# A change to a kernel

A Trainium2 kernel in Tile. Each change is traced through the code before it is run; then its result is given, and at the end why.

## The inputs

From the reference program:

~~~python
D_MODEL = 1024
BATCH = 1
SEQ = 512
DEPTH = 4
DEC_BATCH = 8
DEC_SEQ = 1
PAST_LEN = 512
PAGE_SIZE = 128
N_MIXERS = 3
N_A = (DEPTH + 2) // 3
N_B = (DEPTH + 1) // 3
N_C = DEPTH // 3
NSA_HEADS = 16
NSA_KV_HEADS = 4
NSA_GROUP = NSA_HEADS // NSA_KV_HEADS
HEAD_DIM = D_MODEL // NSA_HEADS
Q_WIDTH = NSA_HEADS * HEAD_DIM
KV_WIDTH = NSA_KV_HEADS * HEAD_DIM
NSA_IN = Q_WIDTH + 6 * KV_WIDTH + 3 * NSA_HEADS
CMP_LEN = 32
CMP_STRIDE = 16
SLC_BLOCK = 64
TOP_N = 16
WINDOW = 512
Q_BLOCK = 128
FORCE_BONUS = 1e3
ATTN_SCALE = HEAD_DIM ** -0.5
NEG_INF = -1e30
GMLP_WIDTH = D_MODEL
GMLP_GROUPS = 8
GMLP_GROUP_DIM = GMLP_WIDTH // GMLP_GROUPS
GMLP_CHUNK = 128
HGRN_EXPAND = 128
HGRN_HEADS = D_MODEL // HGRN_EXPAND
HGRN_DK = HGRN_EXPAND
HGRN_DV = D_MODEL // HGRN_HEADS
HGRN_WIDTH = HGRN_HEADS * HGRN_DK
HGRN_CHUNK = 64
FFN_HIDDEN = ((8 * D_MODEL + 3 * 256 - 1) // (3 * 256)) * 256
DEEPNORM_ALPHA = (2 * DEPTH) ** 0.25
DEEPNORM_BETA = (8 * DEPTH) ** -0.25
~~~

The reference program's inputs, by name, type and shape:

~~~text
x_prompt: float32 [1, 512, 1024]
x_sample: float32 [8, 1, 1024]
cache_cmp_kv: float32 [2, 40, 128, 2, 4, 64]
cache_slc_kv: float32 [2, 40, 128, 2, 4, 64]
cache_win_kv: float32 [2, 8, 512, 2, 4, 64]
state_hgrn: float32 [1, 8, 8, 128, 128]
page_table: int32 [8, 4]
ln_gain: float32 [4, 2, 1024]
ln_bias: float32 [4, 2, 1024]
ffn_w_in: float32 [4, 1024, 5632]
ffn_w_out: float32 [4, 2816, 1024]
nsa_w_in: float32 [2, 1024, 2608]
nsa_b_gate: float32 [2, 48]
nsa_w_cmp: float32 [2, 2, 32, 64, 64]
nsa_pe_cmp: float32 [2, 2, 32, 64]
nsa_w_out: float32 [2, 1024, 1024]
gmlp_w_in: float32 [1, 1024, 2048]
gmlp_b_in: float32 [1, 2048]
gmlp_ln_v: float32 [1, 2, 1024]
gmlp_w_sp: float32 [1, 8, 128, 128]
gmlp_b_sp: float32 [1, 8, 128]
gmlp_w_out: float32 [1, 1024, 1024]
hgrn_w_in: float32 [1, 1024, 4096]
hgrn_lb_logits: float32 [4, 1024]
hgrn_norm_gain: float32 [1, 128]
hgrn_w_out: float32 [1, 1024, 1024]
~~~

## The kernel

This version passes the check below. Parts that the changes do not touch are left out, as marked.

~~~python
from contextlib import ExitStack
import concourse.bass as bass
import concourse.tile as tile
from concourse import mybir
from concourse._compat import with_exitstack
FT = mybir.dt.float32
FR = mybir.dt.float32r
I32 = mybir.dt.int32
AF = mybir.ActivationFunctionType
OP = mybir.AluOpType
AX = mybir.AxisListType
DEPTH = 4
TP, TS = 512, 8
T = TP + TS
HS = ((0, 256), (256, 520))
ALPHA = (2 * DEPTH) ** 0.25
EPS = 1e-5
CH = (8, 7, 7)
PLAIN = 3
NFF = sum(CH)
SLOTS = 39
WM, WV = 3, 0
HORD, HF, HW, BUILD, SW0, SWAIT, HRATE, EARLY = (0, 1, 2, 3), 6, 1, 3, 0, 8, 2, 6
LAG, PVLAG, DEFER = 2, 3, 1
RATE, RATE2, CRATE, STEPS = 4, 4, 1, 1
CWAIT, EWAIT, AHEAD, QWAIT = 8, 5, 5, 2
LN_EXP, SIGMOID, GELU, SILU = 6, 2, 10, 18
FACTORS = ("A11", "S2", "S1", "A12", "S3", "S4", "A22")
SUMS = {4: "S1", 5: "S2", 6: "S3"}
HALF = T // 2
def chain(*gs):
    for g in gs:
        yield from g
def alternate(*gs):
    live = list(gs)
    while live:
        for x in list(live):
            try:
                next(x)
                yield
            except StopIteration:
                live.remove(x)
def wait(n):
    for _ in range(n):
        yield
def step(g, n):
    for _ in range(n):
        next(g, None)
def run(g):
    for _ in g:
        pass
class Weights:
    def __init__(self, net):
        self.net, self.nc = net, net.nc
        self.items, self.raw, self.ready, self.sums = [], {}, {}, {}
        self.steps, self.pos = [], {}
        self.nd = self.n = 0
        self.rawn, self.ahead = 3, 5
        self.sub = (None, None)
    def plan(self, aps):
        i0 = len(self.items)
        for ap in aps:
            i = len(self.items)
            self.items.append((ap,))
            for p in range(-(-ap.shape[1] // 512)):
                self.add((i, p), lambda i=i, p=p: self.part(i, p))
        return list(range(i0, len(self.items)))
    def plan_pairs(self, pairs):
        i0 = len(self.items)
        for n, pair in enumerate(pairs):
            i = len(self.items)
            self.items.append(pair)
            for q, name in enumerate(FACTORS):
                early = SUMS.get(q) if n + 1 < len(pairs) else None
                def step(i=i, q=q, name=name, early=early, first=n == 0):
                    if q == 0:
                        for x in ("S1", "S2", "S3", "S4") if first else ("S4",):
                            self.sum(i, x)
                    self.factor(i, name)
                    if early:
                        self.sum(i + 1, early)
                self.add((i, name), step)
        return list(range(i0, len(self.items)))
    def add(self, key, f):
        self.pos[key] = len(self.steps)
        self.steps.append((key, f))
    def dma(self):
        ts = []
        for ap in self.items[self.nd]:
            t = self.net.flat(FT)
            self.nc.sync.dma_start(t[:, :ap.shape[1]], ap)
            ts.append(t)
        self.raw[self.nd] = ts
        self.nd += 1
    def taken(self, i):
        while self.nd <= i:
            self.dma()
        return self.raw[i]
    def split(self, key, src, eng):
        n = src.shape[1]
        t = self.net.flat(FR)
        h, l = t[:, :n], t[:, 512:512 + n]
        self.nc.scalar.copy(h, src)
        (eng or self.nc.vector).tensor_sub(l, src, h.bitcast(FT))
        self.ready[key] = h, l
    def part(self, i, p):
        n = self.items[i][0].shape[1]
        self.split((i, p), self.taken(i)[0][:, 512 * p:min(n, 512 * p + 512)], self.sub[p])
    def quarter(self, i, r, c):
        return self.taken(i)[r][:, 512 * c:512 * c + 512]
    def sum(self, i, name):
        q = lambda r, c: self.quarter(i, r - 1, c - 1)
        t = self.sums[i, name] = self.net.fsum()
        g = self.nc.gpsimd
        if name == "S1":
            g.tensor_add(t, q(2, 1), q(2, 2))
        elif name == "S2":
            g.tensor_sub(t, self.sums[i, "S1"], q(1, 1))
        elif name == "S3":
            g.tensor_sub(t, q(1, 1), q(2, 1))
        else:
            g.tensor_sub(t, q(1, 2), self.sums[i, "S2"])
    def factor(self, i, name):
        if name[0] == "A":
            src = self.quarter(i, int(name[1]) - 1, int(name[2]) - 1)
        else:
            src = self.sums.pop((i, name))
        self.split((i, name), src, None)
    def need(self, *key):
        lim = min(len(self.steps), self.pos[key] + 1 + self.ahead)
        while self.n < lim:
            self.steps[self.n][1]()
            self.n += 1
        last = self.steps[lim - 1][0][0]
        while self.nd < len(self.items) and self.nd <= last + self.rawn:
            if sum(len(x) for x in self.items[last + 1:self.nd + 1]) > self.rawn:
                break
            self.dma()
        return self.ready[key]
class Split:
    def __init__(self, net):
        self.net, self.h, self.l = net, {}, {}
        self.pend = {}
    def pair(self, j):
        if j not in self.h:
            self.h[j], self.l[j] = self.net.slot(FR), self.net.slot(FR)
        return self.h[j], self.l[j]
    def put(self, k, c0, c1, src):
        h, l = self.pair(k // 2)
        self.net.split(h[:, k % 2, c0:c1], l[:, k % 2, c0:c1], src)
    def put2(self, j, c0, c1, src):
        h, l = self.pair(j)
        self.net.split(h[:, :, c0:c1], l[:, :, c0:c1], src)
    def get(self, k, c0, c1):
        for i in (c0, -k):
            if i in self.pend:
                run(self.pend.pop(i))
        return self.h[k // 2][:, k % 2, c0:c1], self.l[k // 2][:, k % 2, c0:c1]
class Net:
    def __init__(self, ctx, tc, a):
        self.tc, self.nc, self.a = tc, tc.nc, a
        self.cp = ctx.enter_context(tc.tile_pool(name="cp", bufs=1))
        self.gp = ctx.enter_context(tc.tile_pool(name="gp", bufs=SLOTS))
        self.sm = ctx.enter_context(tc.tile_pool(name="sm", bufs=2))
        self.rp = self.sm
        self.pp = ctx.enter_context(tc.tile_pool(name="pp", bufs=8, space=bass.MemoryType.PSUM))
        self.W = Weights(self)
        self.x = self.cp.tile([128, 8, T], FT, name="x")
        self.X = Split(self)
        self.par = []
        self.tab, self.regs, self.later, self.bound = None, {}, [], None
    def ps(self):
        return self.pp.tile([128, 512], FT, name="ps", tag="ps")
    def slot(self, dt=FT):
        return self.gp.tile([128, 2, 528], dt, name="g", tag="g")
    def flat(self, dt=FT):
        return self.slot(dt).rearrange("p a b -> p (a b)")
    def small(self, name, n, bufs=1, dt=FT):
        return self.sm.tile([128, n], dt, name=name, tag=name, bufs=bufs)
    def row(self):
        return self.rp.tile([128, 264], FT, name="row", tag="row", bufs=8)
    def setup(self):
# ... lines 183 to 190 left out
        self.ones = self.cp.tile([128, 128], FT, name="ones")
        nc.gpsimd.memset(self.ones, 1.0 / 1024)
        self.ones8 = self.cp.tile([128, 128], FT, name="ones8")
        nc.gpsimd.memset(self.ones8, 1.0 / 128)
        self.eps = self.cp.tile([128, 1], FT, name="eps")
        nc.gpsimd.memset(self.eps, EPS)
        self.ident = self.cp.tile([128, 128], FT, name="ident")
        nc.scalar.dma_start(self.ident, a["ident"])
        gb = self.cp.tile([128, 9, 2, 8], FT, name="lngb")
        nc.scalar.dma_start(gb, a["ln_gb"])
        self.gb = gb
        self.gn = self.cp.tile([128, 9, 8], FT, name="lngn")
        nc.gpsimd.tensor_scalar(self.gn, gb[:, :, 0, :], -0.5, None, op0=OP.mult)
        self.ptt = self.cp.tile([1, 32], I32, name="ptt")
        nc.scalar.dma_start(self.ptt, a["page_table"].rearrange("a b -> (a b)")[None, :])
        for j in range(4):
            self.X.put2(j, 0, c, self.xpair(j, 0, c))
        def rest():
            for j in range(4):
                self.X.put2(j, c, T, self.xpair(j, c, T))
                yield
        self.X.pend[c] = self.spawn(rest(), 0.5)
    def split(self, h, l, src):
        self.nc.scalar.copy(h, src)
        self.nc.vector.tensor_sub(l, src, h.bitcast(FT))
    def spawn(self, g, rate=1.0):
        self.par.append([g, rate, 0.0])
        return g
    def flush(self):
        while self.later:
            self.later.pop(0)()
    def tick(self):
        self.flush()
        for x in list(self.par):
            x[2] += x[1]
            while x[2] >= 1:
                x[2] -= 1
                try:
                    next(x[0])
                except StopIteration:
                    self.par.remove(x)
                    break
    def drain(self):
        while self.par:
            self.tick()
    def mm(self, unit, nk, R, half, ks=None, p=None):
        nc = self.nc
        c0, c1 = HS[half]
# ... lines 239 to 241 left out
        for k in ks or range(nk):
            H, L = self.W.need(unit, k // 4)
            s = slice(k % 4 * 128, k % 4 * 128 + 128)
            a, b = R.get(k, c0, c1)
            nc.tensor.matmul(p[:, :n], H[:, s], a, start=k == 0, stop=False)
            nc.tensor.matmul(p[:, :n], L[:, s], a, start=False, stop=False)
            nc.tensor.matmul(p[:, :n], H[:, s], b, start=False, stop=k == nk - 1)
            if k % 2:
                self.tick()
        return p
    @staticmethod
    def order(n, first, last):
        o = [(i, 0) for i in range(first)] + [(i, 1) for i in range(first)]
        for i in range(first, n - last):
            o += [(i, 0), (i, 1)]
        return o + [(i, 0) for i in range(n - last, n)] + [(i, 1) for i in range(n - last, n)]
    def ln(self, cols, li, sums, pair, X=None, out=None, direct=False):
        nc = self.nc
        late = []
        def rest():
            l, x, h = late.pop(0)
            nc.vector.tensor_sub(l, x, h.bitcast(FT))
        c0, c1 = cols
        n = c1 - c0
        yield from wait(WM)
        pm = self.ps()
        nc.tensor.matmul(pm[:, :n], self.ones, sums[:, :n], start=True, stop=True)
        yield
        q, sq = [], []
        for j in range(4):
            xs = pair(j, c0, c1)
            if j % 2 == 0:
                sq.append(self.flat()[:, :4 * n].rearrange("p (b t) -> p b t", b=4))
            nc.vector.tensor_sub(xs, xs, pm[:, None, :n].to_broadcast([128, 2, n]))
            nc.scalar.activation(sq[-1][:, 2 * (j % 2):2 * (j % 2) + 2], xs, AF.Square)
            if j % 2:
                yield
        for j in range(2):
            if direct:
                q += [sq[j][:, i] for i in range(4)]
            else:
                q.append(self.row()[:, :n])
                nc.vector.tensor_reduce(q[-1], sq[j].rearrange("p b t -> p t b"), op=OP.add, axis=AX.X)
            yield
        yield from wait(WV)
        pv = self.ps()
        for i, r in enumerate(q):
            nc.tensor.matmul(pv[:, :n], self.ones, r, start=i == 0, stop=i == len(q) - 1)
        y = self.row()[:, :n]
        yield
# ... lines 292 to 294 left out
        for j in range(4):
            xs = pair(j, c0, c1)
            nc.vector.tensor_mul(xs, xs, y[:, None, :].to_broadcast([128, 2, n]))
            hl = X.pair(j) if X is not None else None
            for k in (0, 1):
                g, b = (t[:, li, 2 * j + k:2 * j + k + 1] for t in (self.gn, self.gb[:, :, 1]))
                if X is not None:
                    nc.scalar.activation(hl[0][:, k, c0:c1], xs[:, k], AF.Identity, scale=g, bias=b)
                if X is None and k == 0:
                    nc.scalar.activation(xs[:, k], xs[:, k], AF.Identity, scale=g, bias=b)
                else:
                    nc.gpsimd.tensor_scalar(xs[:, k], xs[:, k], g, b, op0=OP.mult, op1=OP.add)
            if X is not None:
                late.append((hl[1][:, :, c0:c1], xs, hl[0][:, :, c0:c1]))
            elif out is not None:
                out(j, c0, c1, xs)
            if len(late) > 1:
                rest()
            yield
        while late:
            rest()
            yield
    def table(self, i):
        nc = self.nc
        if self.tab != i:
            self.tab = i
            nc.scalar.add_instruction(mybir.InstLoadActFuncSet(
                act_func_set_id=i, name=nc.get_next_instruction_name(), engine=mybir.EngineType.Activation))
    def guess(self, ys, vs):
        self.table(LN_EXP)
        for y, v in zip(ys, vs):
            self.nc.scalar.activation(y, v, AF.Ln, bias=self.eps[:, 0:1])
        for y in ys:
            self.nc.scalar.activation(y, y, AF.Exp, scale=-0.5)
    def newton(self, ys, vs):
        nc = self.nc
        ws = [self.row()[:, :y.shape[1]] for y in ys]
        for w, y, v in zip(ws, ys, vs):
            nc.vector.scalar_tensor_tensor(w, v, EPS, y, op0=OP.add, op1=OP.mult)
        for w, y in zip(ws, ys):
            nc.vector.tensor_mul(w, w, y)
        for w, y in zip(ws, ys):
            nc.vector.scalar_tensor_tensor(y, w, -3.0, y, op0=OP.add, op1=OP.mult)
    def xpair(self, j, c0, c1):
        return self.x[:, 2 * j:2 * j + 2, c0:c1]
    def add_sum(self, sums, m, blk, prev, n):
        s = sums[:, :n]
        if m == 1:
            self.nc.gpsimd.tensor_add(s, prev, blk)
        elif m > 1:
            (self.nc.vector if m == 7 else self.nc.gpsimd).tensor_add(s, s, blk)
    def out_proj(self, units, nk, R, scale, li, first=0, last=7, final=False, early=0):
        nc = self.nc
        X = Split(self)
        out = None
        if final:
            out = lambda j, c0, c1, xs: nc.sync.dma_start(self.a["yT"][:, 2 * j:2 * j + 2, c0:c1], xs)
        if li is not None:
            sums = [self.row() for h in range(2)]
        order = self.order(8, first, min(last, 8 - first) if li is not None else 0)
        ps = [self.mm(units[m], nk, R, h, range(nk - 1)) for m, h in order[:early]]
        for i, (m, h) in enumerate(order):
            p = self.mm(units[m], nk, R, h, [nk - 1], ps[i]) if i < early else self.mm(units[m], nk, R, h)
            c0, c1 = HS[h]
            n = c1 - c0
            xs = self.x[:, m, c0:c1]
            if scale is not None:
                nc.vector.scalar_tensor_tensor(xs, xs, scale, p[:, :n], op0=OP.mult, op1=OP.add)
            else:
                nc.vector.tensor_add(xs, xs, p[:, :n])
            if li is not None:
                self.add_sum(sums[h], m, xs, self.x[:, 0, c0:c1], n)
                if m == 7:
                    X.pend[c0] = self.spawn(self.ln((c0, c1), li, sums[h], self.xpair, None if final else X, out,
                                                    final and h == 1))
        if li is not None:
            self.X = X
    def plan_ffn(self, layer):
        a = self.a
        u, j0 = [], 0
        f = lambda ap: ap.rearrange("p k c -> p (k c)")
        for c, n in enumerate(CH):
            pairs = [tuple(f(a["ffn_in"][layer, j, s]) for s in range(2)) for j in range(j0, j0 + n)]
            m = PLAIN if c == 0 else 0
            u.append((self.W.plan([x for pair in pairs[:m] for x in pair]), self.W.plan_pairs(pairs[m:])))
            u.append(self.W.plan([f(a["ffn_out"][layer, m, :, j0:j0 + n]) for m in range(8)]))
            j0 += n
        return u
    def fsum(self):
        return self.fp.tile([128, HALF * 2], FT, name="fsum", tag="fsum", bufs=5)[:, :512]
    def right(self, X, B):
        nc = self.nc
        x = lambda r, c, j: self.x[:, 4 * r - 4 + 2 * j:4 * r - 2 + 2 * j, HALF * (c - 1):HALF * c]
        for n in ("T1", "T2", "T3", "T4"):
            B[n] = [self.flat(FR)[:, :4 * HALF].rearrange("p (k t) -> p k t", k=4) for _ in range(2)]
        for j in range(2):
            t = {}
            for n, o, p, q in (("T1", nc.vector, x(1, 2, j), x(1, 1, j)), ("T2", nc.vector, x(2, 2, j), "T1"),
                               ("T3", nc.gpsimd, x(2, 2, j), x(1, 2, j)), ("T4", nc.gpsimd, "T2", x(2, 1, j))):
                t[n] = self.fp.tile([128, HALF * 2], FT, name="fsum", tag="fsum", bufs=5).rearrange(
                    "p (k t) -> p k t", k=2)
                o.tensor_sub(t[n], t.get(p, p) if isinstance(p, str) else p, t[q] if isinstance(q, str) else q)
                self.split(B[n][0][:, 2 * j:2 * j + 2], B[n][1][:, 2 * j:2 * j + 2], t[n])
                yield
        for r, c in ((1, 1), (2, 1), (2, 2)):
            B[f"B{r}{c}"] = r, c
    def factor(self, X, B, name, k):
        if name[0] == "T":
            return B[name][0][:, k], B[name][1][:, k]
        r, c = int(name[1]), int(name[2])
        k += 4 * r - 4
        s = slice(HALF * (c - 1), HALF * c)
        return X.h[k // 2][:, k % 2, s], X.l[k // 2][:, k % 2, s]
    def prod(self, u, left, X, B, name, p, start=True):
        nc = self.nc
        H, L = self.W.need(u, left)
        p = p[:, :HALF]
        for k in range(4):
            s = slice(k * 128, k * 128 + 128)
            a, b = self.factor(X, B, name, k)
            nc.tensor.matmul(p, H[:, s], a, start=start and k == 0, stop=False, skip_group_check=True)
            nc.tensor.matmul(p, L[:, s], a, start=False, stop=False, skip_group_check=True)
            nc.tensor.matmul(p, H[:, s], b, start=False, stop=k == 3, skip_group_check=True)
            if k % 2:
                self.tick()
    def frow(self):
        return self.fp.tile([128, HALF], FT, name="frow", tag="frow", bufs=7)
    def gated(self, u, X, B, out, last):
        nc = self.nc
        a, b, c, d = (None,) * 4
        prod = lambda left, right, p, start=True: self.prod(u, left, X, B, right, p, start)
        a = self.ps()
        prod("A11", "B11", a)
        s1, u2, s5, g0, u3, c21 = [self.frow() for _ in range(6)]
        nc.scalar.copy(s1, a[:, :HALF])
        out()
        b = self.ps()
        prod("S2", "T2", b)
        nc.vector.tensor_add(u2, s1, b[:, :HALF])
        c = self.ps()
        prod("S1", "T1", c)
        nc.scalar.copy(s5, c[:, :HALF])
        prod("A12", "B21", a, False)
        self.table(SILU)
        nc.scalar.activation(g0, a[:, :HALF], AF.Silu)
        prod("S3", "T3", b, False)
        nc.vector.tensor_add(u3, s1, b[:, :HALF])
        nc.gpsimd.tensor_add(s5, s5, u3)
        prod("S4", "B22", c, False)
        nc.vector.tensor_add(u2, u2, c[:, :HALF])
        self.table(SILU)
        nc.scalar.activation(u2, u2, AF.Silu)
        nc.gpsimd.tensor_mul(u2, u2, s5)
        d = self.ps()
        prod("A22", "T4", d)
        nc.vector.tensor_sub(c21, u3, d[:, :HALF])
        (nc.vector if last else nc.gpsimd).tensor_mul(g0, g0, c21)
        return u2, g0
    def ffn(self, layer, u):
        nc = self.nc
        X = self.X
        if layer == 1:
            self.spawn(self.bounds())
        with self.tc.tile_pool(name="fp", bufs=1) as self.fp:
            self.ffn_body(layer, u, X)
    def ffn_body(self, layer, u, X):
        nc = self.nc
        B = {}
        right = None
        for c, n in enumerate(CH):
            hid = Split(self)
            plain, pairs = u[2 * c]
            m = len(plain) // 2
            for j, h in self.order(m, m, 0):
                c0, c1 = HS[h]
                w = c1 - c0
                pg = self.mm(plain[2 * j], 8, X, h)
                if h == 1 and right is None:
                    right = self.spawn(self.right(X, B), 1)
                pu = self.mm(plain[2 * j + 1], 8, X, h)
                g = self.row()[:, :w]
                self.table(SILU)
                nc.scalar.activation(g, pg[:, :w], AF.Silu)
                nc.vector.tensor_mul(g, g, pu[:, :w])
                hid.put(j, c0, c1, g)
            if right is not None:
                run(right)
            late = []
            def out():
                while late:
                    late.pop(0)()
            for j, pair in enumerate(pairs):
                last = j == len(pairs) - 1
                y1, y0 = self.gated(pair, X, B, out, last)
                late.append(lambda j=m + j, y=y1: hid.put(j, HALF, T, y))
                late.append(lambda j=m + j, y=y0: hid.put(j, 0, HALF, y))
            out()
            end = c == len(CH) - 1
            self.out_proj(u[2 * c + 1], n, hid, ALPHA if c == 0 else None, 2 * layer + 1 if end else None,
                          final=end and layer == DEPTH - 1)
    def plan_gmlp(self, layer):
        a = self.a
        f = lambda ap: ap.rearrange("p k c -> p (k c)")
        self.gm = {}
        return (self.W.plan([f(a["gmlp_in"][m]) for m in list(range(8, 16)) + list(range(8))]),
                self.W.plan([f(a["gmlp_out"][m]) for m in range(8)]))
    def gmlp(self, layer, plan):
        nc, a = self.nc, self.a
        u_in, u_out = plan
        X = self.X
        bin_ = self.small("gbin", 16)
        nc.scalar.dma_start(bin_, a["gmlp_bin"])
        wT = self.flat()[:, :1024].rearrange("p (h t) -> p h t", h=8)
        nc.scalar.dma_start(wT, a["gmlp_spT"])
        bsp = self.flat()[:, :1024].rearrange("p (h t) -> p h t", h=8)
        nc.scalar.dma_start(bsp, a["gmlp_bsp"].to_broadcast([128, 8, 128]))
        w00 = self.small("w00", 8)
        nc.scalar.dma_start(w00, a["gmlp_sp00"].to_broadcast([128, 8]))
        nc.gpsimd.affine_select(wT, wT, pattern=[[0, 8], [1, 128]], base=0, channel_multiplier=-1,
                                compare_op=OP.is_ge, fill=0.0)
        V = [self.slot() for _ in range(4)]
        U = [self.slot() for _ in range(4)]
        O = Split(self)
        sums = [self.row() for h in range(2)]
        def vout(j, c0, c1, xs):
            if c1 == T:
                nc.sync.dma_start(a["gv"][:, 2 * j:2 * j + 2, :], xs[:, :, TP - c0:T - c0])
        vpair = lambda j, c0, c1: V[j][:, :, c0:c1]
        norms = []
        for m, h in self.order(8, 6, 2):
            c0, c1 = HS[h]
            p = self.mm(u_in[m], 8, X, h)
            vs = V[m // 2][:, m % 2, c0:c1]
            self.table(GELU)
            nc.scalar.activation(vs, p[:, :c1 - c0], AF.Gelu, bias=bin_[:, 8 + m:9 + m])
            self.add_sum(sums[h], m, vs, V[0][:, 0, c0:c1], c1 - c0)
            if m == 7:
                norms.append(self.spawn(self.ln(HS[h], 8, sums[h], vpair, out=vout)))
        ready = set()
        def spatial():
# ... lines 535 to 537 left out
            for g in range(9):
                if g < 8:
# ... lines 540 to 547 left out
                    nc.vector.tensor_scalar(w[:, 512:520], v[:, 512:520], w00[:, g:g + 1], bsp[:, g, 0:1],
                                            op0=OP.mult, op1=OP.add)
                    ws[g] = vt, w
                    yield
                if g > 0:
                    vt, w = ws[g - 1]
                    pm = self.ps()
                    for c in range(4):
                        s = slice(c * 128, c * 128 + 128)
                        nc.tensor.matmul(pm[:, s], vt[:, s], wT[:, g - 1, :], start=True, stop=True)
                    nc.vector.tensor_add(w[:, :512].rearrange("p (c t) -> p c t", c=4),
                                         pm.rearrange("p (c t) -> p c t", c=4),
                                         bsp[:, None, g - 1, :].to_broadcast([128, 4, 128]))
                    while g - 1 not in ready:
                        yield
                    us = U[(g - 1) // 2][:, (g - 1) % 2, :520]
                    nc.vector.tensor_mul(us, us, w)
                    O.put(g - 1, 0, T, us)
                    yield
        for m, h in self.order(8, 0, 0):
            c0, c1 = HS[h]
            p = self.mm(u_in[8 + m], 8, X, h)
            self.table(GELU)
            nc.scalar.activation(U[m // 2][:, m % 2, c0:c1], p[:, :c1 - c0], AF.Gelu, bias=bin_[:, m:m + 1])
            if h == 1:
                ready.add(m)
            if m == 2 and h == 0:
                sp = self.spawn(spatial())
        run(sp)
        self.out_proj(u_out, 8, O, ALPHA, 2 * layer)
    def plan_hgrn(self, layer):
        a = self.a
        f = lambda ap: ap.rearrange("p k c -> p (k c)")
        return (self.W.plan([f(a["hgrn_in"][8 * b + h]) for h in range(8) for b in HORD]),
                self.W.plan([f(a["hgrn_out"][m]) for m in range(8)]))
    def bounds(self):
        nc, a = self.nc, self.a
        lg = self.small("hlg", 32).rearrange("p (l h) -> p l h", l=4)
        nc.scalar.dma_start(lg, a["hgrn_lb"])
        ht = self.small("hlt", 32).rearrange("p (l h) -> p l h", l=4)
        lb, oml = ht[:, 0], ht[:, 1]
        gain = self.small("hgain", 2)
        nc.scalar.dma_start(gain[:, 0:1], a["hgrn_gain"])
        t = ht[:, 2]
        yield from wait(40)
        nc.vector.tensor_scalar(gain[:, 1:2], gain[:, 0:1], -0.5, None, op0=OP.mult)
        nc.vector.tensor_max(t, lg[:, 0], lg[:, 1])
        nc.vector.tensor_max(t, t, lg[:, 2])
        nc.vector.tensor_max(t, t, lg[:, 3])
        nc.vector.tensor_sub(lg, lg, t[:, None, :].to_broadcast([128, 4, 8]))
        self.table(LN_EXP)
        nc.scalar.activation(lg, lg, AF.Exp)
        nc.vector.tensor_add(lb, lg[:, 1], lg[:, 2])
        nc.vector.tensor_add(t, lg[:, 0], lg[:, 3])
        nc.vector.tensor_add(t, t, lb)
        nc.vector.reciprocal(t, t)
        nc.vector.tensor_mul(lb, lb, t)
        nc.vector.tensor_scalar(oml, lb, -1.0, 1.0, op0=OP.mult, op1=OP.add)
        self.bound = ht, gain
    def hgrn(self, layer, plan):
        nc, a = self.nc, self.a
        u_in, u_out = plan
        X = self.X
# ... lines 611 to 620 left out
        attn, qs = self.slot(), self.small("hqs", 104)
        nc.gpsimd.memset(attn, 0.0)
        nc.gpsimd.memset(qs, 0.0)
        zero = self.flat()
        nc.gpsimd.memset(zero, 0.0)
        vd, kT = self.flat(FR), self.small("hkt", 256, dt=FR)
        nc.gpsimd.tensor_copy(vd, zero)
        nc.gpsimd.tensor_copy(kT, zero[:, :256])
        vd = vd[:, :1024].rearrange("p (b t) -> p b t", b=8)
        O = Split(self)
        c4 = lambda ap: ap.rearrange("p (c t) -> p c t", c=4)
        sl = lambda c: slice(c * 128, c * 128 + 128)
        def sample(h, QK, FV, G, S0):
            yield from wait(SW0)
            pt = self.ps()
            nc.tensor.transpose(pt[:8, :128], QK[:, 1, 512:520], self.ident)
            nc.tensor.transpose(pt[:8, 128:256], FV[:, 1, 512:520], self.ident)
            nc.gpsimd.tensor_mul(S0, S0, FV[:, 0, 512:520, None].to_broadcast([128, 8, 128]))
            yield
            nc.scalar.copy(kT[:8], pt[:8, :256])
# ... lines 641 to 644 left out
            for r, s in ((64, 0), (32, 64), (0, 0)):
                nc.gpsimd.tensor_mul(vd[r:r + 8], m8[s:s + 8, :, None].to_broadcast([8, 8, 128]),
                                     kT[s:s + 8, None, 128:].bitcast(FT).to_broadcast([8, 8, 128]))
            yield from wait(SWAIT)
            for i in range(2):
                pp = self.ps()
                nc.tensor.matmul(pp, kT[:, :128], vd[:, 4 * i:4 * i + 4, :], start=True, stop=True)
                nc.vector.tensor_add(S0[:, 4 * i:4 * i + 4], S0[:, 4 * i:4 * i + 4], c4(pp))
                yield
# ... lines 654 to 656 left out
            for b in range(8):
                nc.tensor.matmul(ps[:, b:b + 96], S0[:, b], qs[:, b:b + 96], start=True, stop=True)
            yield
            nc.scalar.copy(G[:, 1, 512:520], ps[:, :8])
        def head(h, QK, FV, G, smp):
            f, v, sg, o = FV[:, 0], FV[:, 1], G[:, 0], G[:, 1]
            at = c4(attn[:, h % 2, :512])
            ZB = self.slot()
            B, off = [f[:, :512]], 0
            cur, P = {0: QK}, {}
            def build(i):
# ... lines 668 to 675 left out
                def halves(t, o0, s0):
                    ap = t[:, 0]
                    return bass.AP(tensor=ap.tensor, offset=ap.offset + o0,
                                   ap=[ap.ap[0], [s0, 2], [2 * w, n], [1, w]])
# ... lines 680 to 684 left out
                nc.vector.tensor_mul(nB, b[:, 0], b[:, 1])
                B.append(nB)
                return n
            def odd(ap, i):
                if i == 0:
                    return ap.rearrange("p c (n w) -> p c n w", n=1)
                return ap.rearrange("p c (n b w) -> p c n b w", b=2, w=2 ** (i - 1))[:, :, :, 1]
            def level(i):
                p = P[i] = self.ps()
                qk = cur[i]
                for c in range(4):
                    nc.tensor.matmul(p[:, sl(c)], qk[:, 1, sl(c)], qk[:, 0, sl(c)], start=True, stop=True)
            def put(i):
                out = odd(at, i)
                m = odd(mask[:, i:i + 1, :], i)[:, 0, None].to_broadcast(list(out.shape))
                nc.vector.copy_predicated(out, m, odd(c4(P.pop(i)), i))
            yield from wait(HW)
            for i in range(1, BUILD):
                off += build(i)
                yield
            for i in range(8):
# ... lines 706 to 708 left out
                if i > 1:
                    put(i - 2)
                    cur.pop(i - 2)
                yield
            put(6)
            qk = cur[8]
            pv, pk = self.ps(), self.ps()
# ... lines 716 to 719 left out
            yield
            put(7)
            VK = self.slot()
            vt, kt = VK[:, 0], VK[:, 1]
# ... lines 724 to 727 left out
            for c in range(4):
                nc.tensor.matmul(pz[:, sl(c)], kt[:, sl(c)], vt[:, sl(c)], start=True, stop=True)
            yield
            Z = c4(ZB[:, 0, :512])
            nc.vector.tensor_copy(Z[:, 0], pz[:, :128])
            for c in range(1, 4):
                nc.vector.scalar_tensor_tensor(Z[:, c], Z[:, c - 1], B[-1][:, c:c + 1], pz[:, sl(c)],
                                               op0=OP.mult, op1=OP.add)
            nc.sync.dma_start(a["hp"][h], Z[:, 3])
            yield from wait(3)
# ... lines 738 to 800 left out
    def plan_nsa(self, layer):
        a, j = self.a, layer // 3
        f = lambda ap: ap.rearrange("p k c -> p (k c)")
        return (self.W.plan([f(a["nsa_in"][j, m]) for m in range(21)]),
                self.W.plan([f(a["nsa_out"][j, m]) for m in range(8)]))
    def page(self, i, dst, src):
        if i not in self.regs:
            self.regs[i] = self.nc.sync.value_load(self.ptt[0:1, i:i + 1], min_val=0, max_val=src.shape[0] - 1)
        self.nc.sync.dma_start(dst, src[bass.DynSlice(self.regs[i], 1)])
    def nsa(self, layer, plan):
# ... lines 811 to 813 left out
        X = self.X
        self.W.rawn, self.W.ahead = 2, 3
        sm = self.sm
        ctx = ExitStack()
        self.sm = ctx.enter_context(self.tc.tile_pool(name="np", bufs=2))
# ... lines 819 to 827 left out
        WC = [self.flat()[:, :1024].rearrange("p (l c) -> p l c", l=8) for _ in range(2)]
        kcS = self.sm.tile([128, 2, 2, 9, 32], FT, name="kcS", tag="kcS", bufs=1)
# ... lines 830 to 836 left out
        VC = KV[:, 512:1024].rearrange("p (g c) -> p g c", g=4)
        KN = self.sm.tile([128, 2, 2, 2, 8], FT, name="KN", tag="KN", bufs=1)
        Qd = self.sm.tile([128, 2, 8, 16], FT, name="Qd", tag="Qd", bufs=1)
        nc.gpsimd.memset(Qd, 0.0)
        gt = self.sm.tile([128, 4, 48], FT, name="gt", tag="gt", bufs=1)
# ... lines 842 to 844 left out
        Q, K, V, F = {}, {}, {}, {}
        SG = self.slot()
        sg = SG[:, 0]
        def gates():
# ... lines 849 to 851 left out
            M = SG[:48, 1, :128].rearrange("p (b h) -> p b h", b=8)
# ... lines 853 to 876 left out
        def compress():
            yield from wait(12)
            cm = self.sm.tile([128, 17, 128], FT, name="cm", tag="cm", bufs=1)
# ... lines 880 to 897 left out
            for g in range(4):
                r, o = g % 2 * 64, 64 - g % 2 * 64
                kc = kcS[r:r + 64, 0, g // 2, 8, :31]
                H, L = KV[:, 64 * g:64 * g + 31], KV[:, 64 * g + 32:64 * g + 63]
# ... lines 902 to 915 left out
            for b in range(8):
                cm = self.sm.tile([128, 17, 128], FT, name="cm", tag="cm", bufs=1)
# ... lines 918 to 923 left out
        def attend():
            D, pv, due = {}, [], []
            def defer(f):
                due.append([DEFER, f])
            def flush():
                for x in list(due):
                    if x[0] == 0:
                        x[1]()
                        due.remove(x)
                    x[0] -= 1
            def values(g):
                V[g] = self.slot(FR)
                for br in (1, 2):
                    p = self.ps()
                    kf = F.pop((g, br))
                    for b in range(4):
                        nc.tensor.transpose(p[:, b * 128:b * 128 + 128], kf[:, b * 128:b * 128 + 128], self.ident)
                    v = c4(V[g][:, br - 1, :512])
                    nc.scalar.copy(v[:, :, :64], c4(p)[:, :, 64:])
                    defer(lambda p=p, v=v: nc.vector.tensor_sub(v[:, :, 64:], c4(p)[:, :, 64:], v[:, :, :64].bitcast(FT)))
                    yield
            def scores_cmp(g, qb):
# ... lines 946 to 953 left out
                P = self.slot()
# ... lines 955 to 972 left out
            def scores(g, qb, br):
# ... lines 974 to 978 left out
                for i in range(4):
# ... lines 980 to 983 left out
                    P = Ps[i // 2][:, i % 2, :n]
# ... lines 985 to 992 left out
                for i in range(4):
                    P = Ps[i // 2][:, i % 2, :n]
# ... lines 995 to 1001 left out
            def mix(g, qb, br):
# ... lines 1003 to 1013 left out
                for kb in range(qb + 1):
# ... lines 1015 to 1018 left out
                    PT = self.slot(FR)
# ... lines 1020 to 1022 left out
                    yield from products(PVLAG)
            def products(lag):
                while len(pv) > lag:
                    v, PT, start, stop, g, qb = pv.pop(0)
                    if start:
                        D["o"] = self.ps()
                    o = D["o"]
                    for s in range(2):
                        nc.tensor.matmul(o, v, PT[:, s, :512], start=start and s == 0, stop=stop and s == 1)
                    if lag == 0:
                        yield
                    if stop:
                        yield
                        t = self.flat()[:64, :512]
                        nc.scalar.copy(t, o[64:])
                        w = lambda ap, e: ap.rearrange("p (i e t) -> p i e t", i=2, e=2)[:, :, e]
                        for e in range(2):
                            nc.vector.tensor_add(oT[g][64 * e:64 * e + 64, :, qb * 128:qb * 128 + 128],
                                                 w(o[:64], e), w(t, e))
                        if (g, qb) == (3, 1):
                            done.add("half")
                yield
            late = []
            for g, qb, br in [(g, qb, br) for g in range(4) for qb in range(4) for br in range(3)]:
# ... lines 1047 to 1055 left out
                for _ in alternate(cur[0], chain(*cur[1:])):
                    flush()
                    yield
            for m in late + [wait(DEFER), products(0)]:
                for _ in m:
                    flush()
                    yield
        def sample():
# ... lines 1064 to 1067 left out
            O = self.ps()
            first = [True]
            def acc(out, l, r, stop=False):
                nc.tensor.matmul(out, l, r, start=first[0], stop=stop)
                first[0] = False
            def soft(P, n, br):
                st = self.small("sst", 4, bufs=2)
                nc.vector.tensor_reduce(st[:, 0:1], P[:, :n], op=OP.min, axis=AX.X)
                yield
                self.table(LN_EXP)
                nc.scalar.activation(P[:, :n], P[:, :n], AF.Exp, bias=st[:, 0:1], scale=-1.0, accum_out=st[:, 1:2])
                yield
                nc.vector.reciprocal(st[:, 1:2], st[:, 1:2])
                nc.vector.tensor_mul(st[:, 1:2], st[:, 1:2], g3[:, br:br + 1])
                nc.vector.tensor_scalar(P[:, :n], P[:, :n], st[:, 1:2], None, op0=OP.mult)
                yield
# ... lines 1084 to 1097 left out
            def begin(br):
                S = self.ps()
# ... lines 1100 to 1114 left out
                PP = self.slot()
# ... lines 1116 to 1128 left out
            def end(br):
                P, w = D.pop(br)
                values = rows(br, 1)
                PT = self.flat()[:, :1024].rearrange("p (n b c) -> p n b c", n=4, b=8)
# ... lines 1133 to 1153 left out
            def comp():
                S = self.ps()
# ... lines 1156 to 1163 left out
                PP, VT = self.slot(), self.slot()
# ... lines 1165 to 1182 left out
            def comp_end():
                VT = D.pop(0)
                for n in range(2):
                    acc(O[:, :256], VT[:, 1, n * 128:n * 128 + 128], VT[:, 0, n * 256:n * 256 + 256], stop=n == 1)
                yield
            D = {}
# ... lines 1189 to 1210 left out
        def evac(m, h, p):
# ... lines 1212 to 1222 left out
            if u < 3:
# ... lines 1224 to 1235 left out
                if u:
                    H, L = K[g, u][:, 0], K[g, u][:, 1]
                    s = slice(c0, c0 + pn)
                    nc.scalar.copy(H[:64, s], p[:64, :pn])
                    def rest():
                        nc.vector.tensor_copy(H[64:, s], p[:64, :pn])
                        nc.vector.tensor_sub(L[:64, s], kf[:64, s], H[:64, s].bitcast(FT))
                        nc.vector.tensor_sub(L[64:, s], kf[:64, s], H[:64, s].bitcast(FT))
                        if h == 1:
                            for kv in range(2):
                                nc.vector.tensor_copy(KN[r:r + 64, u - 1, kv, g // 2],
                                                      kf[64 * kv:64 * kv + 64, 512:520])
# ... lines 1248 to 1256 left out
                def rest():
                    for e in range(2):
                        nc.vector.scalar_tensor_tensor(q[side(1 - e), e, c0:c0 + pn], p[side(e), :pn], -0.125,
                                                       q[side(e), e, c0:c0 + pn].bitcast(FT),
                                                       op0=OP.mult, op1=OP.subtract)
                        if h == 1:
                            nc.vector.tensor_scalar(Qd[r:r + 64, g // 2, :, 4 * g + 2 * i + e],
                                                    p[side(e), TP - c0:T - c0], -0.125, None, op0=OP.mult)
                    if h == 1 and i == 1:
                        done.add(g)
# ... lines 1267 to 1283 left out
        O = Split(self)
        def put(half):
            c0, c1 = HS[half]
            for g in range(4):
                O.put2(g, c0, c1, oT[g][:, :, c0:c1])
            yield
        run(put(0))
        O.pend[HS[1][0]] = self.spawn(chain(alternate(att, fill), put(1)), RATE2)
        self.W.rawn, self.W.ahead = 2, 3
        self.out_proj(u_out, 8, O, ALPHA, 2 * layer, first=8)
        self.sm = sm
        self.W.rawn, self.W.ahead = 3, 5
        self.W.sub = (None, None)
        ctx.close()
PHASES = [("nsa", 0), ("ffn", 0), ("gmlp", 1), ("ffn", 1), ("hgrn", 2), ("ffn", 2), ("nsa", 3), ("ffn", 3)]
@with_exitstack
def body(ctx, tc, a, phases=PHASES):
    net = Net(ctx, tc, a)
    ctx.enter_context(tc.manual_schedule())
    plans = [getattr(net, "plan_" + ph[0])(ph[1]) for ph in phases]
    net.setup()
    for ph, pl in zip(phases, plans):
        getattr(net, ph[0])(ph[1], pl)
    net.drain()
    if phases[-1] != PHASES[-1]:
        tc.nc.sync.dma_start(a["yT"], net.x)
def constants(np):
    p = np.arange(128)
    s, t = p[:, None], p[None]
    big = lambda m: np.where(m, 1e30, 0.0)
    levels = [s == t] + [(s // (2 * w) == t // (2 * w)) & (s % (2 * w) < w) & (t % (2 * w) >= w)
                         for w in (1, 2, 4, 8, 16, 32, 64)]
    c, q = np.arange(32)[None, None], np.arange(4)[None, :, None]
    cmp_mask = big((c == 31) | (16 * c + 31 > q * 128 + p[:, None, None])).reshape(128, 128)
    cst = [np.zeros((128, 384)), big(t > s), cmp_mask, s >= 31, s // 16 == np.arange(8)[None],
           s % 16 // 4 == np.arange(4)[None], s // 16 == np.arange(3)[None], s % 16 == np.arange(16)[None]]
    return {"ident": np.eye(128, dtype=np.float32), "hmask": np.stack(levels, 1).astype(np.float32),
            "nsa_cst": np.concatenate([x.astype(np.float32) for x in cst], 1)}
# ... lines 1322 to 1360 left out
    def key_value(c):
        k, v = c[..., 0, :, :], c[..., 1, :, :]
        sh, nd = k.shape[:-3], len(k.shape) - 3
        k = k.reshape(sh + (128, 2, 2, 64)).transpose(tuple(range(nd)) + (nd + 2, nd + 3, nd + 1, nd))
        return np.stack([k.reshape(sh + (128, 256)), v.reshape(sh + (128, 256))], 1)
# ... lines 1366 to 1369 left out
OUTS = {"yT": (128, 8, T), "kv": (2, 12, 128, T), "gv": (128, 8, TS), "hp": (8, 128, 128), "hs": (TS, 8, 128, 128)}
def results(r):
    y = r["yT"].transpose(2, 1, 0).reshape(T, 1024)
    kv = r["kv"].reshape(2, 3, 4, 2, 64, T).transpose(1, 0, 5, 3, 2, 4)
    pages = [x[:, :TP].reshape(2, 4, 128, 2, 4, 64) for x in kv[:2]]
    new = [x[:, TP:].reshape(2, TS, 1, 2, 4, 64) for x in kv]
    out = (y[:TP].reshape(1, TP, 1024), y[TP:].reshape(TS, 1, 1024), pages[0], new[0], pages[1], new[1],
           kv[2][:, :TP].reshape(2, 1, TP, 2, 4, 64), new[2],
           r["gv"].transpose(2, 1, 0).reshape(1, TS, 1, 1024), r["hp"].reshape(1, 1, 8, 128, 128),
           r["hs"].reshape(1, TS, 8, 128, 128))
    return out
def kernel(**inputs):
# ... lines 1382 to 1386 left out
    for name, x in arrays.items():
        args[name] = nc.dram_tensor(name, x.shape, mybir.dt.from_np(x.dtype), kind="ExternalInput").ap()
    for name, shape in OUTS.items():
        args[name] = nc.dram_tensor(name, shape, FT, kind="ExternalOutput").ap()
# ... lines 1391 to 1395 left out
~~~

## The check

Each version is built for the chip and then run in the instruction-level simulator with its race detector on. The run must end, and the outputs must be finite and agree with the reference within bounds. A version can fail by a data race, a semaphore race, a deadlock, NaN or inf, wrong values, a read of memory that it has not written, or a refusal by the build. The simulator fills memory that was never written with NaN and refuses most reads of bytes that still belong to an earlier tile. Tile gives a tile its slot at its first write; tiles of one tag take their slots in the order in which the code first writes them, while other ready work may be reordered; a deadlock over slots is found when the kernel is built.

## Change 1, to the kernel above

~~~diff
--- before.py
+++ after.py
@@ -25,8 +25,9 @@
 RATE, RATE2, CRATE, STEPS = 4, 4, 1, 1
 CWAIT, EWAIT, AHEAD, QWAIT = 8, 5, 5, 2
 LN_EXP, SIGMOID, GELU, SILU = 6, 2, 10, 18
-FACTORS = ("A11", "S2", "S1", "A12", "S3", "S4", "A22")
-SUMS = {4: "S1", 5: "S2", 6: "S3"}
+PRODUCTS = (("A11", "B11", 0), ("S1", "T1", 1), ("S2", "T2", 3), ("A12", "B21", 4), ("S4", "B22", 5),
+            ("S3", "T3", 6), ("A22", "T4", 9))
+SUMLEAD = 4
 HALF = T // 2
 def chain(*gs):
     for g in gs:
@@ -49,37 +50,39 @@
 def run(g):
     for _ in g:
         pass
+def products(n):
+    o = [(7 * i + PRODUCTS[q][2], i, q) for i in range(n) for q in range(7)]
+    return [(i, q) for _, i, q in sorted(o)]
 class Weights:
     def __init__(self, net):
         self.net, self.nc = net, net.nc
         self.items, self.raw, self.ready, self.sums = [], {}, {}, {}
-        self.steps, self.pos = [], {}
+        self.steps, self.pos, self.first, self.early = [], {}, [], {}
         self.nd = self.n = 0
         self.rawn, self.ahead = 3, 5
         self.sub = (None, None)
+        self.lag, self.subs = False, []
     def plan(self, aps):
         i0 = len(self.items)
         for ap in aps:
             i = len(self.items)
             self.items.append((ap,))
+            self.first.append(len(self.steps))
             for p in range(-(-ap.shape[1] // 512)):
                 self.add((i, p), lambda i=i, p=p: self.part(i, p))
         return list(range(i0, len(self.items)))
     def plan_pairs(self, pairs):
         i0 = len(self.items)
-        for n, pair in enumerate(pairs):
-            i = len(self.items)
-            self.items.append(pair)
-            for q, name in enumerate(FACTORS):
-                early = SUMS.get(q) if n + 1 < len(pairs) else None
-                def step(i=i, q=q, name=name, early=early, first=n == 0):
-                    if q == 0:
-                        for x in ("S1", "S2", "S3", "S4") if first else ("S4",):
-                            self.sum(i, x)
-                    self.factor(i, name)
-                    if early:
-                        self.sum(i + 1, early)
-                self.add((i, name), step)
+        self.items += pairs
+        for n, q in products(len(pairs)):
+            key = i0 + n, PRODUCTS[q][0]
+            self.add(key, lambda key=key: self.factor(*key))
+        for i in range(i0, len(self.items)):
+            for x in ("S1", "S2", "S4", "S3"):
+                at = self.pos[i, x] - SUMLEAD
+                self.early.setdefault(at, []).append((i, x))
+                if x == "S1":
+                    self.first.append(at)
         return list(range(i0, len(self.items)))
     def add(self, key, f):
         self.pos[key] = len(self.steps)
@@ -101,8 +104,14 @@
         t = self.net.flat(FR)
         h, l = t[:, :n], t[:, 512:512 + n]
         self.nc.scalar.copy(h, src)
-        (eng or self.nc.vector).tensor_sub(l, src, h.bitcast(FT))
+        self.flush()
+        self.subs.append(lambda: (eng or self.nc.vector).tensor_sub(l, src, h.bitcast(FT)))
+        if not self.lag:
+            self.flush()
         self.ready[key] = h, l
+    def flush(self):
+        while self.subs:
+            self.subs.pop(0)()
     def part(self, i, p):
         n = self.items[i][0].shape[1]
         self.split((i, p), self.taken(i)[0][:, 512 * p:min(n, 512 * p + 512)], self.sub[p])
@@ -124,17 +133,18 @@
         if name[0] == "A":
             src = self.quarter(i, int(name[1]) - 1, int(name[2]) - 1)
         else:
-            src = self.sums.pop((i, name))
+            src = self.sums[i, name]
         self.split((i, name), src, None)
     def need(self, *key):
         lim = min(len(self.steps), self.pos[key] + 1 + self.ahead)
         while self.n < lim:
+            for x in self.early.pop(self.n, ()):
+                self.sum(*x)
             self.steps[self.n][1]()
             self.n += 1
-        last = self.steps[lim - 1][0][0]
-        while self.nd < len(self.items) and self.nd <= last + self.rawn:
-            if sum(len(x) for x in self.items[last + 1:self.nd + 1]) > self.rawn:
-                break
+        if self.n == len(self.steps):
+            self.flush()
+        while self.nd < len(self.items) and self.first[self.nd] < lim + 2 * self.rawn:
             self.dma()
         return self.ready[key]
 class Split:
@@ -390,7 +400,7 @@
         for j in range(2):
             t = {}
             for n, o, p, q in (("T1", nc.vector, x(1, 2, j), x(1, 1, j)), ("T2", nc.vector, x(2, 2, j), "T1"),
-                               ("T3", nc.gpsimd, x(2, 2, j), x(1, 2, j)), ("T4", nc.gpsimd, "T2", x(2, 1, j))):
+                               ("T3", nc.gpsimd, x(2, 2, j), x(1, 2, j)), ("T4", nc.gpsimd, x(2, 1, j), "T2")):
                 t[n] = self.fp.tile([128, HALF * 2], FT, name="fsum", tag="fsum", bufs=5).rearrange(
                     "p (k t) -> p k t", k=2)
                 o.tensor_sub(t[n], t.get(p, p) if isinstance(p, str) else p, t[q] if isinstance(q, str) else q)
@@ -408,7 +418,6 @@
     def prod(self, u, left, X, B, name, p, start=True):
         nc = self.nc
         H, L = self.W.need(u, left)
-        p = p[:, :HALF]
         for k in range(4):
             s = slice(k * 128, k * 128 + 128)
             a, b = self.factor(X, B, name, k)
@@ -419,44 +428,64 @@
                 self.tick()
     def frow(self):
         return self.fp.tile([128, HALF], FT, name="frow", tag="frow", bufs=7)
-    def gated(self, u, X, B, out, last):
+    def gated(self, units, X, B, hid, j0):
         nc = self.nc
-        a, b, c, d = (None,) * 4
-        prod = lambda left, right, p, start=True: self.prod(u, left, X, B, right, p, start)
-        a = self.ps()
-        prod("A11", "B11", a)
-        s1, u2, s5, g0, u3, c21 = [self.frow() for _ in range(6)]
-        nc.scalar.copy(s1, a[:, :HALF])
-        out()
-        b = self.ps()
-        prod("S2", "T2", b)
-        nc.vector.tensor_add(u2, s1, b[:, :HALF])
-        c = self.ps()
-        prod("S1", "T1", c)
-        nc.scalar.copy(s5, c[:, :HALF])
-        prod("A12", "B21", a, False)
-        self.table(SILU)
-        nc.scalar.activation(g0, a[:, :HALF], AF.Silu)
-        prod("S3", "T3", b, False)
-        nc.vector.tensor_add(u3, s1, b[:, :HALF])
-        nc.gpsimd.tensor_add(s5, s5, u3)
-        prod("S4", "B22", c, False)
-        nc.vector.tensor_add(u2, u2, c[:, :HALF])
-        self.table(SILU)
-        nc.scalar.activation(u2, u2, AF.Silu)
-        nc.gpsimd.tensor_mul(u2, u2, s5)
-        d = self.ps()
-        prod("A22", "T4", d)
-        nc.vector.tensor_sub(c21, u3, d[:, :HALF])
-        (nc.vector if last else nc.gpsimd).tensor_mul(g0, g0, c21)
-        return u2, g0
+        st = [{} for _ in units]
+        due = []
+        def defer(n, f):
+            while len(due) < n:
+                due.append([])
+            due[n - 1].append(f)
+        def run_due():
+            for f in due.pop(0) if due else ():
+                f()
+        def silu(t):
+            self.table(SILU)
+            nc.scalar.activation(t, t, AF.Silu)
+        def put(n, j, c, y):
+            c0, c1 = c * HALF, c * HALF + HALF
+            h, l = (t[:, j % 2, c0:c1] for t in hid.pair(j // 2))
+            defer(n, lambda: nc.scalar.copy(h, y))
+            defer(n + 1, lambda: nc.vector.tensor_sub(l, y, h.bitcast(FT)))
+        for i, q in products(len(units)):
+            left, right, _ = PRODUCTS[q]
+            s, j, last = st[i], j0 + i, i == len(units) - 1
+            bank = "xyxzyxx"[q]
+            new = bank not in s
+            if new:
+                s[bank] = self.ps()
+            p = s[bank][:, :HALF]
+            self.prod(units[i], left, X, B, right, p, new)
+            run_due()
+            if q in (0, 1, 2, 5):
+                s[q] = self.frow()
+                nc.scalar.copy(s[q], p)
+            eng = nc.vector if last else nc.gpsimd
+            if q == 3:
+                nc.vector.tensor_add(s[0], s[0], p)
+                defer(1, lambda t=s[0]: silu(t))
+            elif q == 4:
+                nc.vector.tensor_add(s[2], s[2], p)
+                defer(1, lambda t=s[2]: silu(t))
+            elif q == 5:
+                defer(1, lambda s=s, e=eng: e.tensor_add(s[1], s[1], s[5]))
+                defer(2, lambda s=s, e=eng: e.tensor_mul(s[1], s[1], s[2]))
+                put(3, j, 1, s[1])
+            elif q == 6:
+                nc.vector.tensor_mul(s[0], s[0], p)
+                put(1, j, 0, s[0])
+        while due:
+            run_due()
     def ffn(self, layer, u):
         nc = self.nc
         X = self.X
         if layer == 1:
             self.spawn(self.bounds())
         with self.tc.tile_pool(name="fp", bufs=1) as self.fp:
+            self.W.lag, self.W.rawn = True, 4
             self.ffn_body(layer, u, X)
+            self.W.flush()
+            self.W.lag, self.W.rawn = False, 3
     def ffn_body(self, layer, u, X):
         nc = self.nc
         B = {}
@@ -479,16 +508,7 @@
                 hid.put(j, c0, c1, g)
             if right is not None:
                 run(right)
-            late = []
-            def out():
-                while late:
-                    late.pop(0)()
-            for j, pair in enumerate(pairs):
-                last = j == len(pairs) - 1
-                y1, y0 = self.gated(pair, X, B, out, last)
-                late.append(lambda j=m + j, y=y1: hid.put(j, HALF, T, y))
-                late.append(lambda j=m + j, y=y0: hid.put(j, 0, HALF, y))
-            out()
+            self.gated(pairs, X, B, hid, m)
             end = c == len(CH) - 1
             self.out_proj(u[2 * c + 1], n, hid, ALPHA if c == 0 else None, 2 * layer + 1 if end else None,
                           final=end and layer == DEPTH - 1)
~~~

### Trace

1. The hunks, in order.
 - Constants: `FACTORS` and `SUMS` go; `PRODUCTS` (left, right, time offset) and `SUMLEAD = 4` come.
 - `products(n)`: an interleaved order over pairs. `Weights` gains `first`, `early`, `lag`, `subs`.
 - `plan` and `plan_pairs` record `first`; sums are scheduled 4 steps before their split (tag `fsum`, 5 slots).
 - `split` may hold back its low-part subtract; `flush` issues it. `factor` no longer pops the sum.
 - `need`: runs early sums, and prefetches raw tiles by step distance (tag `g`, 39 slots).
 - `right`: T4 changes sign. `prod`: the slice of `p` moves to the caller.
 - `gated`: rewritten over all pairs, with PSUM banks x, y, z per pair, `frow` (7 slots) and deferred work.
 - `ffn`: `lag` on, `rawn` 4. `ffn_body`: one call of `gated`.

2. Order from `products`. Offsets 0,1,3,4,5,6,9 with period 7 never tie (9 mod 7 is 2). In step positions for pair i≥1: A11 at 7i-1, S1 at 7i, S2 7i+2, A12 7i+3, S4 7i+4, S3 7i+5, A22 7i+8. Pair 0 has 0,1,2,3,4,5,8. The last pair has A22 directly after S3. Both `plan_pairs` and `gated` use this same function, so splits and uses agree.

3. Is the algebra still right? `bank = "xyxzyxx"[q]`.
 - q0: x = A11·B11 = P1, s0 = P1. q1: y = P5 = S1·T1, s1 = P5.
 - q2: x = P1+P6, s2 = U2. q3: z = P2, s0 = P1+P2 = C11, then Silu.
 - q4: y = P5+P3, and s2 becomes U2+P5+P3 = C12, then Silu.
 - q5: x = U2+P7 = U3, s5 = U3, and s1 = P5+U3 = C22, times Silu(C12).
 - q6: x = U3 + A22·T4. T4 is now B21−T2, from `x(2, 1, j), "T2"`, so x = C21, and `tensor_mul(s[0], s[0], p)` gives Silu(C11)·C21.

 The old body gave the same two products, with T4 = T2−B21 subtracted. The sign change and the accumulation match.

4. Do the accumulation flags hold? `self.prod(units[i], left, X, B, right, p, new)` gives `start` only at the first product into a bank. x is started at q0, then q2, q5 and q6 add. Each `ps()` tile is a full 2 KiB bank, so another pair's start clears only its own bits. The Trainium skill's PSUM page says that the last-matmul flag has no effect and that a synchronised read of a partial sum is allowed. The read is by `nc.scalar.copy(s[q], p)` on the same tile, so Tile orders the next matmul behind it. Banks live at once: x and y and z of one pair, then x and y of the next, about 5 of 8.

5. Deferred work. `run_due` pops `due[0]` after each product; `defer(1, ...)` then fills the next one. At q3 Silu of s0 runs in q4's `run_due`; at q4 Silu of s2 runs in q5's. At q5 the add is due 1, the multiply 2, the copy 3, the subtract 4. The multiply therefore follows Silu of s2. For the last pair q6 runs the add, then puts s0's copy into the same list as s1's multiply; these touch different tiles. `while due: run_due()` empties all before `out_proj`. The lambdas bind `h, l, y` per `put` call and `t`, `s`, `e` by default arguments, so no late binding. GpSimd's operands are all `frow` tiles in SBUF, and Vector instructions take one PSUM input each.

6. `frow` slots. s0 lives 7i-1 to about 7i+10, s1 7i to 7i+9, s2 to 7i+7, s5 to 7i+6. Next pair's s0 and s1 start at 7i+6 and 7i+7. At 7i+9 at most s0, s1, s0', s1', s2' exist: 5 of 7. This closes.

7. Are sums made before use, with the pool open? S1 is summed at 7i-4, S2 at 7i-2, S4 at 7i, S3 at 7i+1. S2 reads S1 and S4 reads S2, both earlier. For the first pairs of a layer S1's sum is at b-3, with b after 12 plain steps. The previous phase's last need is at b-13, so lim is at most b-7; `fsum` is not called before `fp` opens. `need` with `self.taken(i)` loads missing raw tiles.

8. `fsum` slots with the lag. A sum is last read by the subtract issued one split later. At the next pair's S1 (7i+3): S2, S4, S3 and S1' give 4. At the plain part's end lim is b+5: sums S1, S2, S4, S3 and S1' were made; S1 and S2 are finished; S4 (subtract pending), S3 and S1' remain, 3. `right` then adds T1 and T2: 5. At T3, T1 is finished: 3+T2+T3 = 5. At T4: 3+T2+T4 = 5. This fits exactly the 5 slots.

9. `g` slots, 39. In `gated`: X 8, T tiles 8, hid 8, splits 6 (current plus 5). Raw: prefetch while `first < lim + 8`; row 1 lives until just past 7i+3 and row 2 until 7i+8, so at most 3+3 = 6. Sum 36.
 - Between chunks, in `out_proj`: 24 + 7 splits + raw. With lim = E+3, E being the first pair step, pairs 0, 1, 2 have `first` E-3, E+3, E+10 < E+11: 6 raw. Sum 37 there, and 38 at lim = E-9, where 7 raw are live.
 - Plain part, second half, while `right` runs in the second `mm`: X 8, hid 4, 5 splits ahead, raw 5 (pair 0's row 1 ended with A12's subtract in step b+4). T1: 10 plain splits, 32+2 = 34. T3: 9 splits, 31+6 = 37. T4: 8 splits, 30+8 = 38.
 - Last `out_proj`: hid 8, 14 splits, 5 ahead, 5 raw, 32; `ln`'s squares add 2 while units are freed, and X grows as more are freed.

 All stay at or below 38. No slot needs a later instruction to be freed.

10. Could a held-back subtract be missed by a matmul? With ahead 5, `need(pos)` issues steps to pos+5; only the newest can be pending, and it is needed 5 products later. `if self.n == len(self.steps)` flushes the end of the list, where lim is clamped, and `self.W.flush()` ends each layer inside the pool. With `lag` false the flush is immediate, as `nsa`, `gmlp` and `hgrn` expect. Their prefetch (rawn 3, 2 steps per item) is again 3 items ahead.

11. Some lines of `setup`, `head` and `gmlp` are left out; printed lines reach the changed names only through `need`, `rawn`, `ahead` and `sub`, all kept. `hid.pair` tiles are written over 0–260 and 260–520 for each j, so `hid.get` reads written bytes.

12. No fault was found. The riskiest new access is the shared slots during `right`: 5 of 5 `fsum`, 38 of 39 `g`. They close because A12's subtract is flushed in step b+4 and S2's in b+3. The forecast is a pass, with a slot miscount as the main remaining danger.

Verdict before the run: it passes the check (chance of passing: 82 in 100).

### Result

The version passed the check. It also gave the right result on a Trainium2 chip.

## Why change 1 passed

A near version read memory that it had not written, or went out of bounds:

~~~text
RuntimeError: Attempt to read data for sbuf tensor g_34333 (id: 3245) accessed memory that's potentially conflicting with
  - g_29603 (line 183, id: 2755)
  - g_29963 (line 183, id: 2784)
~~~

From that version to this one:

~~~diff
--- before.py
+++ after.py
@@ -143,4 +143,6 @@
             self.steps[self.n][1]()
             self.n += 1
+        if self.n == len(self.steps):
+            self.flush()
         while self.nd < len(self.items) and self.first[self.nd] < lim + 2 * self.rawn:
             self.dma()
~~~

The easiest place to break is the new held-back subtract. `split` copies `h`, flushes the previous low part and only appends its own `tensor_sub(l, ...)` while `lag` is on. With `ahead` at 5, a later split normally issues it before its product.

The list of steps is global: `body` plans all phases first. So `lim` is clamped only near the end of the last `ffn`. The last split, part 1 of the last `ffn_out` unit, has no successor, and `self.W.flush()` in `ffn` comes after `ffn_body`, behind the matmuls that read `L`.

`if self.n == len(self.steps)` with `self.flush()` issues that subtract inside `need`, before the tile is handed out.

The near version lacks exactly these two lines. Its message reports a read of `g_34333` that conflicts with `g_29603` and `g_29963`, tiles that held those bytes earlier. That fits a slot whose high half was written and whose low half was not. The message does not name the matmul; it is likely the `L` operand of that last unit. The rule is the checker's: most reads of bytes still belonging to an earlier tile are refused, and the message shows that this one was. The clamp comes from the code.

The trace in hindsight. Step 10 decided it: it named the flush "where lim is clamped".

False steps:
- Step 4: "about 5 of 8". z is last read at q3 and y at q4, before the next pair starts x; in issue order at most 3 banks are live.
- Step 10: "(rawn 3, 2 steps per item)" for all three mixers; `nsa` sets `rawn` to 2, so 2 items ahead.
- Step 11: "0–260 and 260–520 for each j"; the three plain hidden blocks of chunk 0 write 0–256 and 256–520. Also "only through `need`, `rawn`, `ahead` and `sub`": the printed `plan_*` methods also call the changed `plan` and `plan_pairs`.

Recounted, 5 of 5 `fsum` and 38 of 39 `g` in steps 8 and 9 stand; the pass settles that slot doubt. Step 12 ranked it riskiest, though the near run failed for want of the end flush.

To carry over. When a write is held back until the next call of the same helper, check the last call of the whole list: something must issue its write before the reader, not merely at the end of the enclosing phase.
